# A change to a kernel

A Trainium2 kernel in raw Bass. Each change is traced through the code before it is run; then its result is given, and at the end why.

## The inputs

From the reference program:

~~~python
D_MODEL = 2048
BATCH = 1
SEQ = 512
DEPTH = 1
CHUNK = 64
EPS = 1e-6
SSM_WIDTH = D_MODEL // 4
SSM_GROUP = 16
SSM_GROUPS = SSM_WIDTH // SSM_GROUP
SSM_STATE = 64
MLSTM_WIDTH = D_MODEL - SSM_WIDTH
MLSTM_HEADS = 4
MLSTM_HEAD_DIM = MLSTM_WIDTH // MLSTM_HEADS
CONV_WIDTH = 4
PEER_HEADS = 8
PEER_QUERY_DIM = 256
PEER_NKEYS = 128
PEER_TOPK = 16
PEER_EXPERTS = PEER_NKEYS * PEER_NKEYS
PEER_TOKEN_BLOCK = 128
IN_SPLITS = (SSM_WIDTH, MLSTM_WIDTH, MLSTM_WIDTH, MLSTM_HEADS, MLSTM_HEADS, D_MODEL, D_MODEL)
IN_WIDTH = sum(IN_SPLITS)
IN_OFFSETS = tuple(int(o) for o in np.cumsum(IN_SPLITS)[:-1])
kernel_name = 'hybrid_s5_mlstm_peer_block'
~~~

The reference program's inputs, by name, type and shape:

~~~text
x: float32 [1, 512, 2048]
norm1_g: float32 [1, 2048]
w_in: float32 [1, 2048, 7688]
lam_re: float32 [1, 32, 64]
lam_im: float32 [1, 32, 64]
log_dt: float32 [1, 32]
b_re: float32 [1, 32, 64, 16]
b_im: float32 [1, 32, 64, 16]
c_re: float32 [1, 32, 16, 64]
c_im: float32 [1, 32, 16, 64]
d_skip: float32 [1, 512]
w_glu: float32 [1, 512, 4096]
conv_w: float32 [1, 4, 1536]
conv_b: float32 [1, 1536]
w_q: float32 [1, 4, 384, 384]
w_k: float32 [1, 4, 384, 384]
w_v: float32 [1, 4, 384, 384]
b_i: float32 [1, 4]
b_f: float32 [1, 4]
mh_gain: float32 [1, 1536]
mlstm_skip: float32 [1, 1536]
w_mlstm_out: float32 [1, 1536, 2048]
w_out: float32 [1, 2048, 2048]
norm2_g: float32 [1, 2048]
w_query: float32 [1, 2048, 2048]
key1: float32 [1, 8, 128, 128]
key2: float32 [1, 8, 128, 128]
expert_u: float32 [1, 16384, 2048]
expert_v: float32 [1, 16384, 2048]
norm_f_g: float32 [2048]
~~~

## The kernel

This version passes the check below. Parts that the changes do not touch are left out, as marked.

~~~python
from contextlib import ExitStack
import numpy as np
import concourse.bass as bass
from concourse import mybir
ALU = mybir.AluOpType
ACT = mybir.ActivationFunctionType
AX_X = mybir.AxisListType.X
F32 = mybir.dt.float32
F32R = mybir.dt.float32r
I32 = mybir.dt.int32
U32 = mybir.dt.uint32
P = 128
T = 512
D = 2048
KC = D // P
SSM_W, ML_W, HEADS, HD = 512, 1536, 4, 384
SC, MC, HC = SSM_W // P, ML_W // P, HD // P
TB = T // P
STATE, GROUP, GROUPS = 64, 16, 32
PH, NKEY, TOPK = 8, 128, 16
EPS = 1e-6
UNIT = 2048
U_SSM, U_XM, U_Z, U_GA, U_GB = 0, 4, 16, 28, 44
U_GLU, U_QKV, U_YB, U_WO = 60, 68, 76, 92
U_HEAD = 108
U_FILL = U_HEAD + 6 * PH
U_HOT = U_FILL + 4
GROUPS_E = 32
TD = T - P
BLOCKS = TD // 32
N_UP = 4 * GROUPS_E
N_FILL, N_HOT = 4 * PH, 4 * PH + 4
N_PLAIN = N_HOT + 4 * BLOCKS
U_PLAIN = U_HOT + 4 * BLOCKS
U_DOWN = U_FILL + N_UP - N_FILL
EARLY = GROUPS_E
U_PAIR = U_DOWN + 4 * (EARLY - 1)
N_STREAM = U_PAIR + 8 * (GROUPS_E - EARLY) + 4
GROUPS_D = GROUPS_E // 2
SLOTS = PH * TOPK
FIN_V = 11
TE = TD - P
G1 = 9
G2 = GROUPS_D - G1
J1 = 8 * G1
FIRST_COPIES = N_PLAIN // 4
BATCH1 = 32
def _counts(total, *parts):
    starts, at = [], 0
    for size, times in parts:
        for _ in range(times):
            starts.append((at, min(size, total - at)))
            at += starts[-1][1]
    assert at == total, at
    return starts
SLOTS1 = _counts(SLOTS, (3, N_UP - N_PLAIN - 8 + 4), (2, 4))
BATCHES1 = _counts(SLOTS, (BATCH1, SLOTS // BATCH1))
def _up_count(pairs):
# ... lines 59 to 64 stand in the diff
    return 16 * sum(size for _, size in ALL_BATCHES[b % 2:b + 1:2])
def _batch_of(batches, s):
    return next(b for b, (s0, size) in enumerate(batches) if s0 <= s < s0 + size)
O_GLU, O_QKV, O_YB, O_WO, O_UP = 60, 92, 132, 148, 164
V_G1, V_G2, V_GF, V_DSKIP, V_CW, V_CB, V_GAIN, V_SKIP = 0, 16, 32, 48, 52, 100, 112, 124
V_LRE, V_LIM, V_LDT, V_BI, V_BF, N_VEC = 136, 152, 168, 184, 185, 186
LOG2E, LN2_HI, LN2_LO = 1.4426950408889634, 0.693359375, -2.12194440e-4
ROUND = 12582912.0
HALF_PI = (1.5703125, 4.837512969970703125e-4, 7.54978995489188216e-8)
NEG_BIG = -3.0e38
S5_STEPS, ML_STEPS, PK_STEPS, PICK_STEPS = 99, 14, 73, 70
def build(nc, a, out_d):
    ctx = ExitStack()
    with ctx:
        base = (nc.sbuf_base + 63) // 64 * 64
        room = nc.sbuf_usable_end - base
        def S(name, shape, dt, kb):
            size = 4 * int(np.prod(shape[1:]))
            assert kb * 1024 + size <= room, (name, kb * 1024 + size, room)
            return nc.alloc_sbuf_tensor_at(name, shape, dt, offset=base + int(kb * 1024))
        def sem(name):
            return ctx.enter_context(nc.semaphore(name))
        raw = S("raw", [P, 2, UNIT], F32, 0)
        whi = S("whi", [P, 2, UNIT], F32R, 16)
        wlo = S("wlo", [P, 2, UNIT], F32R, 32)
        vec = S("vec", [P, N_VEC], F32, 202)
        ones = S("ones", [P, P], F32, 202.75)
        ones_r = S("ones_r", [P, P], F32R, 203.25)
        ident = S("ident", [P, P], F32, 203.75)
        tri = S("tri", [P, P], F32, 204.25)
        iota = S("iota", [P, P], F32, 204.75)
        rs = S("rs", [P, T], F32, 205.25)
        sq = S("sq", [P, 2, T], F32, 176)
        ms = S("ms", [P, T], F32, 180)
        nt = S("nt", [P, T], F32, 182)
        xt = S("xt", [P, 2, T], F32, 184)
        sqf = S("sqf", [P, 2, T], F32, 192)
        sq_sum = S("sq_sum", [P, T], F32, 200)
        hn_hi = S("hn_hi", [P, KC, T], F32R, 48)
        hn_lo = S("hn_lo", [P, KC, T], F32R, 80)
        x = S("x", [P, KC, T], F32, 112)
        uT = S("uT", [P, SC, T], F32, 144)
        stage = S("stage", [P, 2, T], F32, 152)
        cp = S("cp", [P, 2, 16, 32], F32, 156)
        craw = S("craw", [P, 2, 16, 32], F32, 160)
        wif = S("wif", [P, KC, 64], F32, 164)
        ust = S("ust", [P, SC, 2, T], F32R, 184)
        sk = S("sk", [P, 4, T], F32R, 144)
        b_raw = S("b_raw", [P, 4, 2, P], F32, 164)
        bk = S("bk", [P, 4, 2, P], F32R, 164)
        b_hi = S("b_hi", [P, 4, 2, P], F32R, 140)
        cc = S("cc", [P, 2, 4, 32], F32, 169)
        pc = S("pc", [P, 2, 9, 4], F32, 170)
        rc = S("rc", [P, 8], F32, 170.5)
        cw = S("cw", [P, 40, 16], F32, 171)
        stab = S("stab", [P, 2, 16, 32], F32, 160)
        ptab = S("ptab", [P, 2, 9, 16], F32, 174)
        gt = S("gt", [P, 4, T], F32, 184)
        gout = S("gout", [P, 3, T], F32, 192)
        tab = S("tab", [P, 2, 2, T], F32, 112)
        bus = S("bus", [P, 2, T], F32, 120)
        rin = S("rin", [P, 2, T], F32, 124)
        wst = S("wst", [P, 2, T], F32, 128)
        rout = S("rout", [P, 2, T], F32, 132)
        dtmp = S("dtmp", [P, 2, T], F32, 136)
        ptmp = S("ptmp", [P, 2, T], F32, 140)
        uc = S("uc", [P, T], F32, 198)
        xcs = S("xcs", [P, 2, 2, T], F32R, 120)
        xms = S("xms", [P, 2, 2, T], F32R, 132)
        cv = S("cv", [P, 2, T], F32, 128)
        y_hi = S("y_hi", [P, SC, T], F32R, 176)
        y_lo = S("y_lo", [P, SC, T], F32R, 184)
        sgt = S("sgt", [P, 2, T], F32, 112)
        vt = S("vt", [P, 2, T], F32, 116)
        sa = S("sa", [P, 2, T], F32, 132)
        xc_hi = S("xc_hi", [P, MC, T], F32R, 48)
        xc_lo = S("xc_lo", [P, MC, T], F32R, 72)
        q_hi = S("q_hi", [P, HC, T], F32R, 96)
        q_lo = S("q_lo", [P, HC, T], F32R, 102)
        k_hi = S("k_hi", [P, HC, T], F32R, 108)
        k_lo = S("k_lo", [P, HC, T], F32R, 114)
        v_hi = S("v_hi", [P, TB, HD], F32R, 120)
        v_lo = S("v_lo", [P, TB, HD], F32R, 126)
        p_hi = S("p_hi", [P, TB, T], F32R, 132)
        p_lo = S("p_lo", [P, TB, T], F32R, 140)
        m_bc = S("m_bc", [P, T], F32, 148)
        em_bc = S("em_bc", [P, T], F32, 150)
        sz = S("sz", [P, HC, T], F32, 158)
        hs = S("hs", [P, 2, T], F32, 164)
        xcf = S("xcf", [P, 2, T], F32, 168)
        pf = S("pf", [P, 2, T], F32, 172)
        xm_hi = S("xm_hi", [P, HC, T], F32R, 176)
        xm_lo = S("xm_lo", [P, HC, T], F32R, 182)
        ex = S("ex", [P, 2, T], F32, 188)
        hh = S("hh", [P, HC, T], F32, 192)
        rd = S("rd", [P, T], F32, 198)
        gcol = S("gcol", [P, TB], F32, 207.25)
        gh = S("gh", [P, HC, T], F32, 152)
        hs2 = S("hs2", [P, T], F32, 200)
        yb_hi = [S(f"yb_hi{i}", [P, ML_W], F32R, kb) for i, kb in enumerate((104, 116))]
        yb_lo = [S(f"yb_lo{i}", [P, ML_W], F32R, kb) for i, kb in enumerate((110, 122))]
        mg_hi = S("mg_hi", [P, KC, T], F32R, 96)
        mg_lo = S("mg_lo", [P, KC, T], F32R, 128)
        yal = S("yal", [P, 2, T], F32, 160)
        sbl = S("sbl", [P, 2, T], F32, 164)
        mt = S("mt", [P, 2, T], F32, 168)
        xres = S("xres", [P, 2, T], F32, 172)
        h2 = S("h2", [P, KC, T], F32, 48)
        t_hi = S("t_hi", [P, KC, T], F32R, 96)
        t_lo = S("t_lo", [P, KC, T], F32R, 128)
        key_both = S("key_both", [P, 2, PH, 2, NKEY], F32R, 160)
        key_hi, key_lo = key_both[:, 0], key_both[:, 1]
        scs = S("scs", [P, 2, T], F32, 184)
        key_raw = S("key_raw", [P, PH, 2, NKEY], F32, 188)
        qq_hi = S("qq_hi", [P, 2, T], F32R, 80)
        qq_lo = S("qq_lo", [P, 2, T], F32R, 84)
        tq = S("tq", [P, 2, T], F32, 176)
        tw = S("tw", [P, 256], F32, 196)
        v12 = S("v12", [P, 2, TB, TOPK], F32, 197)
        i12u = S("i12u", [P, 2, TB, TOPK], U32, 197.5)
        i12 = S("i12", [P, 2, TB, TOPK], F32, 198)
        cand = S("cand", [P, TB, TOPK, TOPK], F32, 88)
        eq = S("eq", [P, TB * TOPK, TOPK], F32, 92)
        tv = S("tv", [P, TB, TOPK], F32, 198.5)
        pos = S("pos", [P, TB, TOPK], U32, 198.75)
        ab_u = S("ab_u", [P, 2, TB, TOPK], U32, 199)
        ab = S("ab", [P, 2, TB, TOPK], F32, 199.5)
        ge = S("ge", [P, TB, TOPK], F32, 200)
        gz = S("gz", [P, 2, TB], F32, 200.25)
        slot = S("slot", [P, 3, TB, PH, TOPK], F32, 176)
        sgl = S("sgl", [P, 2, T], F32, 192)
        slot_t = S("slot_t", [P, 2, T], F32, 82)
        gate_hi = S("gate_hi", [P, T], F32R, 80)
        gate_lo = S("gate_lo", [P, T], F32, 86)
        hot_i = S("hot_i", [P, 2, 8, P], F32R, 48)
        hot_j = S("hot_j", [P, 2, 8, P], F32, 56)
        hot_jg = S("hot_jg", [P, 2, 8, 2, P], F32R, 64)
        gst = S("gst", [P, 2, P, 32], F32, 160)
        gl = S("gl", [P, 2, TD], F32, 196)
        gg = S("gg", [P, 2, 6144], F32, 80)[:, :, 0:BLOCKS * 256].rearrange("p r (n w) -> p r n w", w=256)
        act_room = S("act_room", [P, 2, 14336], F32R, 92)[:, :, 6144:14336]
        actb = act_room[:, :, 0:16 * TD].rearrange("p r (a j t) -> p r a j t", a=2, t=TD)
        acts = act_room[:, :, 0:16 * TE].rearrange("p r (a j t) -> p r a j t", a=2, t=TE)
        idx_f = S("idx_f", [P, 4, SLOTS], F32, 88)
        tok = S("tok", [P, 1], F32, 90)
        idx_v = S("idx_v", [P, 4, SLOTS], U32, 92)
        idx_e = S("idx_e", [P, SLOTS], U32, 94)
        gate3 = S("gate3", [P, SLOTS], F32, 94.5)
        el = S("el", [P, SLOTS], F32, 95)
# ... lines 214 to 219 stand in the diff
        tok1 = S("tok1", [P, 1], F32, 90.25)
        idx_v1 = S("idx_v1", [P, SLOTS], U32, 90.5)
        idx_e1 = S("idx_e1", [P, SLOTS], U32, 91)
        gate1 = S("gate1", [P, SLOTS], F32, 91.5)
        el1 = S("el1", [P, SLOTS], F32, 88)
        ac1 = S("ac1", [P, SLOTS], F32, 88.5)
        sql = S("sql", [P, 4, T], F32, 140)
        hg = S("hg", [P, KC - FIN_V, T], F32, 148)
        fin = S("fin", [P, KC, T], F32, 104)
        def bank(name):
            return ctx.enter_context(nc.psum_tensor(name, [P, T], F32))
        mm = [bank("mm0"), bank("mm1")]
        sb_ = [bank("sc0"), bank("sc1")]
        dn, st = bank("dn"), bank("st")
        pv = [bank("pv0"), bank("pv1")]
        heads_out = [pv[0], pv[1], st]
        qkv_bank = [mm[0], mm[1], sb_[0], sb_[1], mm[0], mm[1], mm[0], mm[1], mm[0], mm[1]]
        bank_parts = [b[:].rearrange("p (t a j) -> p t a j", t=2, a=2) for b in (pv[0], pv[1], sb_[0], sb_[1])]
        vo = [pv[0], pv[1], sb_[0], sb_[1]]
        vo2 = [vo, [mm[0], mm[1], dn, st]]
        halves1 = [b[:, TE * i:TE * i + TE] for b in vo2[0] + vo2[1] for i in range(2)]
        key_bank = [[sb_[0], sb_[1]], [dn, st]]
        hsq = (hs[:, 0, :], hs[:, 1, :], hs2[:])
        eqs = (eq[:], cand[:].rearrange("p b k a -> p (b k) a"))
        spill = nc.dram_tensor("spill", (44, P, T), F32).ap()
        xm_d = nc.dram_tensor("xm_d", (MC, 2, P, T), F32R).ap()
        xc_d = nc.dram_tensor("xc_d", (MC, 2, P, T), F32R).ap()
        u_d = nc.dram_tensor("u_d", (SC, 2, P, T), F32R).ap()
        uf_d = nc.dram_tensor("uf_d", (SC, P, T), F32).ap()
        ya_d = nc.dram_tensor("ya_d", (KC, P, T), F32).ap()
        ev_d = nc.dram_tensor("ev_d", (NKEY * NKEY, D), F32).ap()
        gates_d = nc.dram_tensor("gates_d", (3, HEADS, T), F32).ap()
        h2_d = nc.dram_tensor("h2_d", (P, KC, T), F32).ap()
        up_d = nc.dram_tensor("up_d", (N_UP, P, T), F32).ap()
        up1_d = nc.dram_tensor("up1_d", (N_PLAIN, P, P), F32).ap()
        g_d = nc.dram_tensor("g_d", (BLOCKS, P, P, 32), F32).ap()
        raw_in = [sem("raw_in0"), sem("raw_in1")]
        hi_done, lo_done = sem("hi_done"), sem("lo_done")
        proj_done, proj_free = sem("proj_done"), sem("proj_free")
        vec_in, x_in = sem("vec_in"), [sem(f"x_in{i}") for i in range(4)]
        wif_in, craw_in = sem("wif_in"), sem("craw_in")
        const_done = sem("const_done")
        sq_done, qsum_done, ssq_done, rt_done = sem("sq_done"), sem("qsum_done"), sem("ssq_done"), sem("rt_done")
        xn_done, ahi_done, sqa_done, u3_done = sem("xn_done"), sem("ahi_done"), sem("sqa_done"), sem("u3_done")
        alo_done = [sem("alo_done0"), sem("alo_done1")]
        stage_out = [sem("stage_out0"), sem("stage_out1")]
        if_done, ge_sem, gates_done, gates_out = sem("if_done"), sem("ge_sem"), sem("gates_done"), sem("gates_out")
        small_done, chunk_done = sem("small_done"), sem("chunk_done")
        u_moved, sk_in, bk_done = sem("u_moved"), sem("sk_in"), sem("bk_done")
        bu_done, bus_done, tab_done, rot_done = sem("bu_done"), sem("bus_done"), sem("tab_done"), sem("rot_done")
        scan_done, out_r_done, out_i_done = sem("scan_done"), sem("out_r_done"), sem("out_i_done")
        cm_done, yp_done, yg_done, yhi_done, ylo_done = sem("cm_done"), sem("yp_done"), sem("yg_done"), sem("yhi_done"), sem("ylo_done")
        sg_done, ya_done = sem("sg_done"), sem("ya_done")
        sa_in, ya_out = [sem("sa_in0"), sem("sa_in1")], [sem("ya_out0"), sem("ya_out1")]
        xm_in, sz_in, bcst_in = sem("xm_in"), sem("sz_in"), sem("bcst_in")
        cv_done, silu_done, xchi_done, xclo_done = sem("cv_done"), sem("silu_done"), sem("xchi_done"), sem("xclo_done")
        xm_out = [sem("xm_out0"), sem("xm_out1")]
        xc_out, xc_in = [sem("xc_out0"), sem("xc_out1")], [sem("xc_in0"), sem("xc_in1")]
        xmhi_done, xmlo_done = sem("xmhi_done"), sem("xmlo_done")
        qkv_hi_done = sem("qkv_hi_done")
        s_done, en_done, ex_done = sem("s_done"), sem("en_done"), sem("ex_done")
        pf_done, phi_done, plo_done = sem("pf_done"), sem("phi_done"), sem("plo_done")
        den_done, pv_done, pv_free, hz_done = sem("den_done"), sem("pv_done"), sem("pv_free"), sem("hz_done")
        mu_done, hc_done, hsq_done, var_done = sem("mu_done"), sem("hc_done"), sem("hsq_done"), sem("var_done")
        xs_done, hf_done, hfhi_done, hflo_done = sem("xs_done"), sem("hf_done"), sem("hfhi_done"), sem("hflo_done")
        yl_in = [sem("yl_in0"), sem("yl_in1")]
        mt_done, mghi_done, mglo_done = sem("mt_done"), sem("mghi_done"), sem("mglo_done")
        xr_in = [sem("xr_in0"), sem("xr_in1")]
        key_in, khi_done, klo_done = sem("key_in"), sem("khi_done"), sem("klo_done")
        qp_done, qhi_done, qlo_done = sem("qp_done"), sem("qhi_done"), sem("qlo_done")
        sco_done, sco_free = sem("sco_done"), sem("sco_free")
        gsub_done, gexp_done, eqm_done, slot_done = sem("gsub_done"), sem("gexp_done"), sem("eqm_done"), sem("slot_done")
        eq_done = sem("eq_done")
        tr_done, trc_done = sem("tr_done"), sem("trc_done")
        glo_done, hotj_done, hot_done = sem("glo_done"), sem("hotj_done"), sem("hot_done")
        hot_used, gcopy_done, gps_free = sem("hot_used"), sem("gcopy_done"), sem("gps_free")
        gst_out = [sem("gst_out0"), sem("gst_out1")]
        up_out, up_in = [sem("up_out0"), sem("up_out1")], [sem("up_in0"), sem("up_in1")]
        h2_copied, g_in = sem("h2_copied"), sem("g_in")
        gated_done, acthi_done, actlo_done = sem("gated_done"), sem("acthi_done"), sem("actlo_done")
        v_done, v_free, half_done = sem("v_done"), sem("v_free"), sem("half_done")
        el_in, ac_done, acc_done = [sem("el_in0"), sem("el_in1")], sem("ac_done"), sem("acc_done")
        gv_in = [sem(f"gv_in{i}") for i in range(4)]
# ... lines 303 to 315 left out
        def _(sp):
# ... lines 317 to 347 left out
            for g in range(GROUPS_D - 1):
                for v in range(8):
# ... lines 350 to 355 left out
                    if v in GATE_STEPS and g + 2 < GROUPS_D:
                        sp.wait_ge(gated_done, 8 * g + 9)
                        nb = (BLOCKS if g + 2 >= G1 else TE // 32) // 4
                        piece = GATE_STEPS.index(v)
# ... lines 360 to 378 left out
        def _(pool):
# ... lines 380 to 390 left out
            pool.affine_select(out=ident[:], in_=ident[:], compare_op=ALU.not_equal, fill=1.0, base=0,
                               pattern=[[-1, P]], channel_multiplier=1).then_inc(const_done, 1)
            pool.affine_select(out=tri[:], in_=tri[:], compare_op=ALU.is_ge, fill=0.0, base=0,
                               pattern=[[1, P]], channel_multiplier=-1).then_inc(const_done, 1)
            pool.iota(iota[:], [[1, P]], base=0, channel_multiplier=0,
# ... lines 396 to 521 left out
            def add_square(r, d, buf, b):
                pool.wait_ge(qsum_done, (KC + 1) * r + d + 1)
                pool.wait_ge(sq_done, KC * (r + 1) + d + 1)
                pool.tensor_tensor(sq_sum[:], sq_sum[:], buf[:, b, :], ALU.add).then_inc(qsum_done, 1)
# ... lines 526 to 528 left out
                for b in range(2):
                    add_square(0, 2 * p + b, sq, b)
                    pool.wait_ge(proj_free, O_WO + 2 * p + b + 1)
                    pool.dma_start(xres[:, b, :], a["xT"][:, 2 * p + b + 2, :]).then_inc(xr_in[b], 16)
            for b in range(2):
                add_square(0, KC - 2 + b, sq, b)
            def next_lo(m, k):
                nm, nk = (m, 1) if k == 0 else (m + 1, 0)
                pool.wait_ge(hi_done, 2 * nm + nk + 1)
                pool.tensor_tensor(wlo[:, nk, :], raw[:, nk, :], whi[:, nk, :].bitcast(F32), ALU.subtract)\
                    .then_inc(lo_done, 1)
            pool.wait_ge(proj_free, O_UP)
            pool.dma_start(h2_d, h2[:]).then_inc(h2_copied, 16)
            pool.wait_ge(khi_done, 1)
            pool.wait_ge(lo_done, U_HEAD + 4)
            pool.tensor_tensor(key_lo, key_raw[:], key_hi.bitcast(F32), ALU.subtract).then_inc(klo_done, 1)
            def indices(hd):
                for r in range(2):
                    pool.wait_ge(eq_done, 2 * hd + r + 1)
                    for tb in range(TB):
                        e = eqs[r][:, tb * TOPK:(tb + 1) * TOPK, :]
                        last = pool.tensor_tensor(
                            e, e, i12[:, r, tb, :].unsqueeze(1).to_broadcast([P, TOPK, TOPK]), ALU.mult)
                    last.then_inc(eqm_done, 1)
            def head_lo(hd, units):
                for n in units:
                    next_lo(U_HEAD // 2 + 3 * hd + n // 2, n % 2)
            head_lo(0, range(3, 6))
            with pool.Fori(1, PH) as hd:
                head_lo(hd, (0, 1))
                indices(hd - 1)
                head_lo(hd, (2, 3, 4, 5))
            next_lo(U_FILL // 2, 0)
            indices(PH - 1)
            for jj in (1, 2, 3):
                next_lo((U_FILL + jj) // 2, jj % 2)
            ups_flat = up_d.rearrange("n p (t o) -> (n p t) o", o=1)
            ups1_flat = up1_d[0:J1].rearrange("n p (t o) -> (n p t) o", o=1)
            gg_src = g_d.rearrange("n i (g j) t -> g i n (j t)", j=8)
            def activation1(s):
                if s >= SLOTS:
                    return
                b = _batch_of(BATCHES1, s)
                if b >= 2 and s == BATCHES1[b][0]:
                    pool.wait_ge(ac_done, b - 1)
                pool.indirect_dma_start(el1[:, s:s + 1], None, ups1_flat,
                                        bass.IndirectOffsetOnAxis(ap=idx_e1[:, s:s + 1], axis=0))\
                    .then_inc(el_in[b % 2], 16)
            def rows1(s):
                if s >= 4:
                    pool.wait_ge(acc_done, s - 3)
                pool.indirect_dma_start(gv1[s % 4][:], None, ev_d,
                                        bass.IndirectOffsetOnAxis(ap=idx_v1[:, s:s + 1], axis=0),
                                        bounds_check=J1 * P - 1, oob_is_err=False).then_inc(gv_in[s % 4], 16)
            pool.wait_ge(small_done, 2)
            for k in range(2):
                pool.wait_ge(up_out[k], _up_count(J1 // 2))
            for s in range(2 * BATCH1):
                activation1(s)
            pool.wait_ge(hot_used, 8 + 16 * BLOCKS)
            for b in range(2):
                pool.wait_ge(gst_out[b], 16 * (BLOCKS // 2))
            pool.wait_ge(ev_out, 16 * N_UP)
            for s in range(4):
                rows1(s)
            pool.dma_start(gg[:, 0, 0:TE // 32, :], gg_src[0][:, 0:TE // 32, :]).then_inc(g_in, 16)
            for s in range(4, SLOTS):
                rows1(s)
                activation1(s - 4 + 2 * BATCH1)
            pool.wait_ge(acc_done, SLOTS)
            def load_residual(q):
                pool.dma_start(h2[:, 4 * q:4 * q + 4, :], h2_d[:, 4 * q:4 * q + 4, :]).then_inc(h2_copied, 16)
            pool.wait_ge(proj_done, O_UP + N_UP)
            def activation(s):
                if s >= SLOTS:
                    return
                b = _batch_of(SLOTS2, s)
                if s == SLOTS2[b][0]:
                    pool.wait_ge(ac_done, NB1 + b - 1)
                pool.indirect_dma_start(el[:, s:s + 1], None, ups_flat,
# ... lines 609 to 631 stand in the diff
                add_square(1, d, sqf, d % 2)
            pool.wait_ge(small_done, 3)
            for d in range(FIN_V, KC):
                pool.wait_ge(hg_done, d - FIN_V + 1)
                pool.tensor_tensor(fin[:, d, :], hg[:, d - FIN_V, :], rs[:], ALU.mult).then_inc(finp_done, 1)
        @block.scalar
        def _(act):
            def met():
                act.wait_ge(const_done, 4)
            def split_hi(m, k, free=None):
                act.wait_ge(raw_in[k], 16 * m + 16)
                if free is not None:
                    act.wait_ge(*free)
                act.activation(whi[:, k, :], raw[:, k, :], ACT.Copy).then_inc(hi_done, 1)
            def next_hi(m, k, free):
                nm, nk = (m, 1) if k == 0 else (m + 1, 0)
                split_hi(nm, nk, free)
            def root(r):
                act.wait_ge(ms_done, r + 1)
                act.activation(rs[:], ms[:], ACT.Abs_reciprocal_sqrt).then_inc(rt_done, 1)
            act.wait_ge(const_done, 4)
            act.activation(ones_r[:], ones[:], ACT.Copy).then_inc(const_done, 1)
            g1 = vec[:, V_G1:V_G1 + KC]
            act.wait_ge(vec_in, 16)
            for d in range(KC):
                p = d // 2
                if d % 4 == 0:
                    act.wait_ge(x_in[d // 4], 16)
                act.activation(hn_hi[:, d, :], x[:, d, :], ACT.Copy, scale=g1[:, d:d + 1]).then_inc(ahi_done, 1)
                if p >= 2 and d % 2 == 0:
                    act.wait_ge(ssq_done, 2 * p - 2)
                act.activation((sq, sqf)[p % 2][:, d % 2, :], x[:, d, :], ACT.Square).then_inc(sq_done, 1)
                if d == 3:
                    split_hi(0, 0)
            split_hi(0, 1)
            root(0)
            split_hi(1, 0, (proj_done, 1))
            split_hi(1, 1, (proj_done, 2))
            split_hi(2, 0, (proj_done, 3))
            for d in range(KC):
                act.wait_ge(xn_done, d + 1)
                if d < KC - 1:
                    act.wait_ge(u3_done, d + 1)
                else:
                    act.wait_ge(proj_done, SC)
                act.activation(hn_hi[:, d, :], x[:, d, :], ACT.Copy).then_inc(ahi_done, 1)
            act.wait_ge(proj_free, SC)
            def spilled(m, k, func):
                next_hi(m, k, (proj_done, 2 * m + k))
                act.wait_ge(proj_done, 2 * m + k + 1)
                act.wait_ge(stage_out[k], 16 * (m - U_Z // 2))
                act.activation(stage[:, k, :], mm[k][:], func).then_inc(proj_free, 1)
                act.wait_ge(proj_free, 2 * m + k + 1)
                act.dma_start(spill[2 * m + k - U_Z], stage[:, k, :]).then_inc(stage_out[k], 16)
            def conv_high(n, k):
                act.wait_ge(cv_done, n + 1)
                act.activation(cv[:, k, :], cv[:, k, :], ACT.Silu).then_inc(silu_done, 1)
                met()
                act.wait_ge(silu_done, n + 1)
                act.wait_ge(xc_out[k], 16 * (n // 2))
                act.activation(xcs[:, k, 0, :], cv[:, k, :], ACT.Copy).then_inc(xchi_done, 1)
            def mlstm_tile(m, k, first=False):
                n = 2 * (m - U_XM // 2) + k
                next_hi(m, k, (proj_done, 2 * m + k))
                if not first:
                    conv_high(n - 1, 1 - k)
                act.wait_ge(proj_done, 2 * m + k + 1)
                act.wait_ge(xm_out[k], 16 * (m - U_XM // 2))
                act.activation(stage[:, k, :], mm[k][:], ACT.Copy).then_inc(xmhi_done, 1)
                act.activation(xms[:, k, 0, :], mm[k][:], ACT.Copy).then_inc(proj_free, 1)
            mlstm_tile(U_XM // 2, 0, first=True)
            mlstm_tile(U_XM // 2, 1)
            with act.Fori(U_XM // 2 + 1, U_Z // 2) as m:
                for k in range(2):
                    mlstm_tile(m, k)
            conv_high(MC - 1, 1)
            ev_dst = ev_d.rearrange("(g i j) (q c) -> g q i j c", i=P, j=4, q=4)
            def gather_rows(g, q):
                act.dma_start(ev_dst[g, q], a["stream"][U_DOWN + 4 * g + q].rearrange("i (j c) -> i j c", j=4))\
                    .then_inc(ev_out, 16)
# ... lines 712 to 758 left out
            def tail_squares(h, buf):
                for c in range(HC):
                    act.wait_ge(hc_done, 3 * h + c + 1)
                    act.activation(hsq[c], buf[:, c, :], ACT.Square).then_inc(hsq_done, 1)
# ... lines 763 to 765 left out
            def tail_high(h, buf, blocks=range(HC)):
                for c in blocks:
                    met()
                    act.wait_ge(hf_done, 3 * h + c + 1)
                    act.activation(xc_hi[:, 3 * h + c, :], buf[:, c, :], ACT.Copy).then_inc(hfhi_done, 1)
# ... lines 771 to 996 left out
        def _(dve):
# ... lines 998 to 1026 left out
            def norm_mean(r, sums=st):
                dve.wait_ge(ssq_done, KC + r)
                dve.tensor_scalar(ms[:], sums[:], 1.0 / D, EPS, ALU.mult, ALU.add).then_inc(ms_done, 1)
# ... lines 1030 to 1145 left out
            def conv(n, k):
                one, count = stepper(ml_step, 3 * n)
# ... lines 1148 to 1252 left out
            with dve.Fori(0, SC) as c:
                one, count = stepper(s5_step, S5_STEPS * c)
# ... lines 1255 to 1311 left out
                assert count[0] == S5_STEPS, count
# ... lines 1313 to 1321 left out
            def centre(h, buf):
                dve.wait_ge(mu_done, h + 1)
                for c in range(HC):
                    dve.scalar_tensor_tensor(buf[:, c, :], st[:], -1.0 / HD, gh[:, c, :], ALU.mult, ALU.add)\
# ... lines 1326 to 1332 left out
            def finished_low(h, buf):
                for c in range(HC):
                    dve.wait_ge(hfhi_done, 3 * h + c + 1)
                    dve.tensor_tensor(xc_lo[:, 3 * h + c, :], buf[:, c, :], xc_hi[:, 3 * h + c, :].bitcast(F32),
                                      ALU.subtract).then_inc(hflo_done, 1)
            def gain(one, h, buf):
                for c in range(HC):
                    one(dve.scalar_tensor_tensor(buf[:, c, :], buf[:, c, :], cols(V_GAIN, MC)[:, 3 * h + c, :], rs[:],
                                                 ALU.mult, ALU.mult), wait=c == HC - 1)
            def skip(h, c, buf):
                dve.wait_ge(xs_done, 3 * h + c + 1)
                dve.scalar_tensor_tensor(buf[:, c, :], xcf[:, c % 2, :], cols(V_SKIP, MC)[:, 3 * h + c, :],
                                         buf[:, c, :], ALU.mult, ALU.add).then_inc(hf_done, 1)
# ... lines 1346 to 1426 left out
            one, count = stepper(ml_step, 3 * MC)
# ... lines 1428 to 1576 left out
            one, count = stepper(pk_step, 0)
            picks(one, 0)
            assert count[0] == PICK_STEPS, count
            with dve.Fori(1, PH) as hd:
                one, count = stepper(pk_step, PICK_STEPS + PK_STEPS * (hd - 1))
# ... lines 1582 to 1584 left out
                assert count[0] == PK_STEPS, count
            one, count = stepper(pk_step, PICK_STEPS + PK_STEPS * (PH - 1))
# ... lines 1587 to 1595 left out
            step(dve.scalar_tensor_tensor(idx_f[:, 0, :], j_g, float(NKEY), i_g, ALU.mult, ALU.add))
            step(dve.scalar_tensor_tensor(idx_e[:], idx_f[:, 0, :], float(T), tok[:].to_broadcast([P, SLOTS]),
                                          ALU.mult, ALU.add))
            def row_index(out, i_s, j_s):
                step(dve.tensor_scalar(idx_f[:, 1, :], j_s, 1.5, 0.25, ALU.subtract, ALU.mult))
                step(dve.tensor_scalar(idx_f[:, 1, :], idx_f[:, 1, :], ROUND, None, ALU.add))
                step(dve.tensor_scalar(idx_f[:, 1, :], idx_f[:, 1, :], -ROUND, None, ALU.add))
                step(dve.scalar_tensor_tensor(idx_f[:, 2, :], idx_f[:, 1, :], 508.0, j_s, ALU.mult, ALU.add))
                step(dve.scalar_tensor_tensor(out, i_s, 4.0, idx_f[:, 2, :], ALU.mult, ALU.add))
            row_index(idx_v[:, 0, :], i_g, j_g)
            step(dve.tensor_copy(gate3[:], gate_g))
            i_cols, j_cols = (slot_t[:, v, :].rearrange("p (n w) -> p n w", w=8) for v in range(2))
            g_cols = gate_hi[:].bitcast(F32).rearrange("p (n w) -> p n w", w=8)
            iota_b = iota[:].unsqueeze(1).to_broadcast([P, 8, P])
            dve.wait_ge(h2_copied, 16)
            lo_cols = gate_lo[:].rearrange("p (n w) -> p n w", w=8)
            def hot_rows(n8, b):
                dve.wait_ge(hot_used, 4 * n8 + 4)
                dve.tensor_tensor(hot_j[:, b, :, :], iota_b, j_cols[:, n8, :].unsqueeze(2).to_broadcast([P, 8, P]),
                                  ALU.is_equal).then_inc(hotj_done, 1)
                dve.tensor_tensor(hot_i[:, b, :, :], iota_b, i_cols[:, n8, :].unsqueeze(2).to_broadcast([P, 8, P]),
                                  ALU.is_equal)
                dve.wait_ge(hotj_done, n8 + 1)
                dve.tensor_tensor(hot_jg[:, b, :, 0, :], hot_j[:, b, :, :],
                                  g_cols[:, n8, :].unsqueeze(2).to_broadcast([P, 8, P]), ALU.mult)
                dve.tensor_tensor(hot_jg[:, b, :, 1, :], hot_j[:, b, :, :],
                                  lo_cols[:, n8, :].unsqueeze(2).to_broadcast([P, 8, P]), ALU.mult)\
                    .then_inc(hot_done, 1)
            def gather(n8, s2, s):
                for b in range(4):
                    dve.wait_ge(gcopy_done, 4 * n8 + b + 1)
                    part = gst[:, s2, :, 8 * s + 2 * b:8 * s + 2 * b + 2]
                    dve.tensor_tensor(part, part, bank_parts[b][:, :, 1, :].rearrange("p t j -> p j t"), ALU.add)\
                        .then_inc(gps_free, 1)
            dve.sem_inc(gps_free, 4)
            dve.wait_ge(glo_done, 1)
            dve.wait_ge(lo_done, U_HOT + 1)
            hot_rows(0, 0)
            gate_1, i_1, j_1 = (slot[:, v, TB - 2, :, :].rearrange("p h k -> p (h k)") for v in range(3))
            step(dve.tensor_scalar(tok1[:], tok[:], -float(TD), None, ALU.add))
            step(dve.tensor_scalar(idx_f[:, 3, :], j_1, float(J1 - 1), None, ALU.min))
            step(dve.scalar_tensor_tensor(idx_f[:, 0, :], idx_f[:, 3, :], float(NKEY), i_1, ALU.mult, ALU.add))
            step(dve.scalar_tensor_tensor(idx_e1[:], idx_f[:, 0, :], float(P), tok1[:].to_broadcast([P, SLOTS]),
                                          ALU.mult, ALU.add))
            row_index(idx_v1[:], i_1, j_1)
            step(dve.tensor_tensor(idx_f[:, 0, :], j_1, idx_f[:, 3, :], ALU.is_equal))
            dve.tensor_tensor(gate1[:], idx_f[:, 0, :], gate_1, ALU.mult).then_inc(small_done, 1)
            with dve.Fori(0, BLOCKS // 2 - 1) as r:
                for i in range(8):
                    m = U_HOT // 2 + 4 * r + i // 2
                    next_lo(m, i % 2)
                    hot_rows(8 * r + i + 1, (i + 1) % 2)
                    gather(8 * r + i, i // 4, i % 4)
            for i in range(8):
                r = BLOCKS // 2 - 1
                next_lo(U_HOT // 2 + 4 * r + i // 2, i % 2)
                if i < 7:
                    hot_rows(8 * r + i + 1, (i + 1) % 2)
                gather(8 * r + i, i // 4, i % 4)
            def gate(par, v, n, wide):
                nb = BLOCKS if wide else TE // 32
                g3 = gl[:, v % 2, 0:32 * nb].rearrange("p (n t) -> p n t", n=nb)
                dve.tensor_tensor(g3, g3, gg[:, par, 0:nb, :].rearrange("p n (j t) -> p n j t", j=8)[:, :, v, :],
                                  ALU.mult).then_inc(gated_done, 1)
            def act_low(par, v, n, wide):
                dst, width = (actb, TD) if wide else (acts, TE)
                dve.wait_ge(acthi_done, n + 1)
                dve.tensor_tensor(dst[:, par, 1, v, :], gl[:, v % 2, 0:width], dst[:, par, 0, v, :].bitcast(F32),
                                  ALU.subtract).then_inc(actlo_done, 1)
            def down_lo(g, v):
                split_lo((U_DOWN + v + 1) // 2 + 4 * g, (v + 1) % 2)
            def add_down(g, q):
                for b in range(4):
                    dve.wait_ge(v_done, 16 * (g - G1) + 4 * q + b + 1)
                    dve.tensor_tensor(h2[:, 4 * q + b, 0:TD], h2[:, 4 * q + b, 0:TD], vo2[q % 2][b][:, 0:TD],
                                      ALU.add).then_inc(v_free, 1)
            def add_first(q):
                dve.wait_ge(half_done, 8 * (G1 - 1) + 2 * q + 2)
                for b in range(4):
                    ins = dve.tensor_tensor(h2[:, 4 * q + b, 0:TE], h2[:, 4 * q + b, 0:TE], halves1[4 * q + b], ALU.add)
# ... lines 1676 to 1688 stand in the diff
                dve.wait_ge(el_in[b % 2], _el_count(b))
                dve.tensor_tensor(ac1[:, s0:s0 + size], el1[:, s0:s0 + size], gate1[:, s0:s0 + size], ALU.mult)\
                    .then_inc(ac_done, 1)
                dve.wait_ge(ac_done, b + 1)
            def weights(b):
                s0, size = SLOTS2[b]
                dve.wait_ge(el_in[(NB1 + b) % 2], _el_count(NB1 + b))
                dve.tensor_tensor(ac[:, s0:s0 + size], el[:, s0:s0 + size], gate3[:, s0:s0 + size], ALU.mult)\
                    .then_inc(ac_done, 1)
                dve.wait_ge(ac_done, len(BATCHES1) + b + 1)
            def early_slots(i):
                for s in range(SLOTS1[i][0], SLOTS1[i][0] + SLOTS1[i][1]):
                    for b, (s0, _) in enumerate(BATCHES1):
                        if s == s0:
                            weights1(b)
                    weigh(s, True)
            def add_gathered(n, t0):
                for b in range(4):
                    dve.wait_ge(acct_done, 4 * n + b + 1)
                    dve.tensor_tensor(h2[:, 4 * b:4 * b + 4, t0:t0 + P], h2[:, 4 * b:4 * b + 4, t0:t0 + P],
                                      vo2[0][b][:].rearrange("p (d t) -> p d t", t=P), ALU.add).then_inc(acct_free, 1)
            def down_group(g):
                s0, size = SLOTS2[g - 1] if g else (0, 0)
                for v in range(8):
                    down_lo(g, v)
                    if v == 0:
                        dve.wait_ge(gn_in, 16 + 64 * g)
                    dve.wait_ge(up_in[v % 2], 64 + 64 * g + 16 * (v // 2) + 16)
                    gate((g + 1) % 2, v, 8 * g + 8 + v, g + 1 >= G1)
                    act_low(g % 2, v, 8 * g + 8 + v, g + 1 >= G1)
                    if g == G1 and v == 3:
                        add_gathered(0, TE)
                        dve.wait_ge(acct_free, 4)
                    if v % 2 == 1 and g == G1 - 1:
                        if v == 1:
                            dve.wait_ge(h2_copied, 80)
                        add_first(v // 2)
                    if v % 2 == 1 and g >= G1:
                        add_down(g, v // 2)
                    if v == 0 and size:
                        weights(g - 1)
                    for s in range(s0 + size * v // 8, s0 + size * (v + 1) // 8):
                        weigh(s, False)
            dve.tensor_scalar(zero_r[:], ident[:], 0.0, None, ALU.mult)
            for b in range(2):
                dve.wait_ge(gst_out[b], 16 * (BLOCKS // 2))
            for i in range(N_UP - N_PLAIN - 8):
                next_lo(U_PLAIN // 2 + i // 2, i % 2)
                early_slots(i)
            dve.wait_ge(g_in, 16)
            for v in range(8):
                next_lo(U_DOWN // 2 - 4 + v // 2, v % 2)
                dve.wait_ge(up_in[v % 2], 16 * (v // 2) + 16)
                gate(0, v, v, False)
                early_slots(N_UP - N_PLAIN - 8 + v)
                act_low(1, v, v, False)
            for g in range(GROUPS_D - 1):
                down_group(g)
            last, size = SLOTS2[-1]
            for v in range(8):
                if v < 7:
                    down_lo(GROUPS_D - 1, v)
                if v == 0:
                    weights(len(SLOTS2) - 1)
                if v < 2:
                    for s in range(last + size * v // 2, last + size * (v + 1) // 2):
                        weigh(s, False)
                if v == 3:
                    add_gathered(1, TD)
                if v % 2 == 1:
                    add_down(GROUPS_D - 1, v // 2)
            dve.wait_ge(v_free, 8 + 16 * G2)
            norm_scale(2, pv[0])
            dve.sem_inc(small_done, 1)
            step(dve.tensor_scalar(pv[1][:], rs[:], 1.0, None, ALU.mult))
            for d in range(FIN_V):
                dve.scalar_tensor_tensor(fin[:, d, :], h2[:, d, :], vec[:, V_GF + d:V_GF + d + 1], pv[1][:],
                                         ALU.mult, ALU.mult).then_inc(fin_done, 1)
        @block.tensor
        def _(pe):
# ... lines 1769 to 2113 left out
            def gathered(n, sums):
                pe.wait_ge(acc_done, SLOTS * (n + 1))
# ... lines 2116 to 2121 left out
            for v in range(8):
                if v == 3:
                    gathered(0, acc1)
# ... lines 2125 to 2130 left out
            for v in range(8):
                if v == 3:
                    gathered(1, acc)
# ... lines 2134 to 2202 left out
def kernel(**inputs):
# ... lines 2204 to 2224 left out
    return np.ascontiguousarray(y.transpose(2, 1, 0)).reshape(1, T, D)
~~~

## The check

Each version is built for the chip and then run in the instruction-level simulator with its race detector on. The run must end, and the outputs must be finite and agree with the reference within bounds. A version can fail by a data race, a semaphore race, a deadlock, NaN or inf, wrong values, a read of memory that it has not written, or a refusal by the build. The simulator fills memory that was never written with NaN and refuses most reads of bytes that still belong to an earlier tile. The race detector takes semaphore waits and drains, with what follows from them, as order. Queue order serves between TensorE's matmuls and transposes, except in the row-tile case below; on another engine it does not order a compute instruction's write after an earlier compute instruction's read, whatever the distance. It also counts as data races, when nothing orders them, two engines on one PSUM bank and 32-partition quadrant, reads included; two matmuls from different row tiles of one tiling mode into one bank and quadrant; and two Pool instructions in which different Q7 cores both read or both write the same 16 partitions, the cores being counted from each operand's start partition. A wait on an engine's compute instruction covers its earlier compute instructions. Most reads of SBUF or PSUM bytes last written under another tensor's name are refused, padding included.

## Change 1, to the kernel above

~~~diff
--- before.py
+++ after.py
@@ -59,6 +59,8 @@
     return 16 * pairs + 16 * min(pairs, N_PLAIN // 2)
 SLOTS2 = _counts(SLOTS, (6, 4), (7, 4), (12, 6), (4, 1))
 GATE_STEPS = (2, 4, 6, 7)
+DEEP = sum(size for _, size in SLOTS2[:4])
+BUFFER2 = [s % 4 if s < DEEP else s % 3 for s in range(SLOTS)]
 NB1 = len(BATCHES1)
 ALL_BATCHES = BATCHES1 + SLOTS2
 def _el_count(b):
@@ -214,6 +216,7 @@
         ac = S("ac", [P, SLOTS], F32, 95.5)
         acc = S("acc", [P, D], F32, 96)
         gv = [S(f"gv{i}", [P, D], F32, kb) for i, kb in enumerate((140, 148, 156))]
+        gv.append(S("gv3", [P, D], F32, 48))
         gv1 = [S(f"gv1_{i}", [P, D], F32, kb) for i, kb in enumerate((48, 56, 64, 72))]
         acc1 = S("acc1", [P, D], F32, 164)
         zero_r = S("zero_r", [P, P], F32R, 199)
@@ -609,23 +612,23 @@
                                         bass.IndirectOffsetOnAxis(ap=idx_e[:, s:s + 1], axis=0))\
                     .then_inc(el_in[(NB1 + b) % 2], 16)
             def rows(s):
-                if s >= 3:
-                    pool.wait_ge(acc_done, SLOTS + s - 2)
-                pool.indirect_dma_start(gv[s % 3][:], None, ev_d,
-                                        bass.IndirectOffsetOnAxis(ap=idx_v[:, 0, s:s + 1], axis=0))\
-                    .then_inc(gv_in[s % 3], 16)
-            for s in range(3):
+                b = BUFFER2[s]
+                if b in BUFFER2[:s]:
+                    pool.wait_ge(acc_done, SLOTS + s - BUFFER2[:s][::-1].index(b))
+                pool.indirect_dma_start(gv[b][:], None, ev_d,
+                                        bass.IndirectOffsetOnAxis(ap=idx_v[:, 0, s:s + 1], axis=0)).then_inc(gv_in[b], 16)
+            for s in range(4):
                 rows(s)
             for k in range(2):
                 pool.wait_ge(up_out[k], _up_count(N_UP // 2))
-            lead = 2 * SLOTS2[1][1]
+            lead = 2 * SLOTS2[1][1] + 2
             for s in range(lead):
                 activation(s)
-            for s in range(3, SLOTS):
+            for s in range(4, SLOTS):
                 rows(s)
-                activation(s - 3 + lead)
-                if s >= 12 and s % 8 == 4 and s < 44:
-                    load_residual((s - 12) // 8)
+                activation(s - 4 + lead)
+                if s >= DEEP + 4 and (s - DEEP) % 4 == 0 and s < DEEP + 20:
+                    load_residual((s - DEEP - 4) // 4)
             pool.wait_ge(gated_done, N_UP)
             pool.memset(sq_sum[:], 0.0).then_inc(qsum_done, 1)
             for d in range(KC - 4):
@@ -1676,13 +1679,15 @@
                     if b % 2 == 1:
                         ins.then_inc(v_free, 1)
             def weigh(s, early):
-                buf, sum_, col_, base, nbuf = (gv1, acc1, ac1, 0, 4) if early else (gv, acc, ac, SLOTS, 3)
-                dve.wait_ge(gv_in[s % nbuf], 16 * ((0 if early else SLOTS // 4) + s // nbuf + 1))
+                buf, sum_, col_, base = (gv1, acc1, ac1, 0) if early else (gv, acc, ac, SLOTS)
+                b = s % 4 if early else BUFFER2[s]
+                fills = s // 4 + 1 if early else SLOTS // 4 + BUFFER2[:s + 1].count(b)
+                dve.wait_ge(gv_in[b], 16 * fills)
                 if s == 0:
                     dve.tensor_scalar(sum_[:], buf[0][:], col_[:, 0:1], None, ALU.mult).then_inc(acc_done, 1)
                 else:
                     dve.wait_ge(acc_done, base + s)
-                    dve.scalar_tensor_tensor(sum_[:], buf[s % nbuf][:], col_[:, s:s + 1], sum_[:], ALU.mult, ALU.add)\
+                    dve.scalar_tensor_tensor(sum_[:], buf[b][:], col_[:, s:s + 1], sum_[:], ALU.mult, ALU.add)\
                         .then_inc(acc_done, 1)
             def weights1(b):
                 s0, size = BATCHES1[b]
~~~

### Trace

1. The diff, hunk by hunk.
 - Constants: `DEEP` is the sum of the first four `SLOTS2` sizes. `BUFFER2` gives each late slot its buffer.
 - Buffers: a fourth, `gv3`, is `[P, D]` F32 at 48 KiB.
 - Pool: `rows` takes its buffer, wait and semaphore from `BUFFER2`. Four rows go first, `lead` becomes `2 * SLOTS2[1][1] + 2`, the loop starts at 4, and `load_residual` moves to other slots.
 - Vector: `weigh` chooses its buffer and its `gv_in` count by `BUFFER2`.

2. Constants. `_counts(SLOTS, (6, 4), (7, 4), (12, 6), (4, 1))` totals 24 + 28 + 72 + 4 = 128, in 15 batches. They start at 0, 6, 12, 18, 24, 31, 38, 45, 52, 64, 76, 88, 100, 112, 124. `DEEP` is 24. `BUFFER2` is 0,1,2,3 repeated through slot 23, then s % 3, so 24→0, 25→1, 26→2, 27→0. No buffer is skipped at the seam.

3. Does `rows` wait for the right earlier use? `BUFFER2[:s][::-1].index(b)` is the distance back minus one, so the previous slot is s − 1 − index. Its `weigh` raises `acc_done` to SLOTS + s − index, which is the value waited for.
 - Slot 3: buffer 3 is unused, no wait. Slot 4: index 3, wait 129, slot 0 done.
 - Slot 24: index 3, wait 149, slot 20 done. Slot 26: wait 151, slot 22 done. Slot 27: index 2, wait 153, slot 24 done.
 - Slot 127: buffer 1, previous 124, wait 253.
 Each matches.

4. `gv_in` counts. Early slots fill each of the four semaphores 128 / 4 = 32 times, so 512. Late `weigh(3)` waits `gv_in[3]` for 16 · 33 = 528, and `rows(3)` adds its 16 to that semaphore. `weigh(23)` counts six 3s and waits 608. `weigh(24)` counts buffer 0 at 0, 4, 8, 12, 16, 20, 24: seven, so 624. Can two fills of one semaphore be in flight? `rows` waits for the earlier slot's `weigh`, which itself waited for that fill's full count, so no. The Trainium skill's DMA page warns about exactly such sharing of one semaphore by transfers in flight, and here each has its own slot.

5. Who owns bytes 48–56 KiB when `rows(3)` writes? `gv3` is 2048 · 4 = 8 KiB, exactly the range of `gv1_0`, and inside `h2` (48–80) it is `h2[:, 0:4, :]`.
 - The last early use of `gv1_0` is slot 124. Pool has `pool.wait_ge(acc_done, SLOTS)` before the late phase, so that read and its fill are done.
 - `hot_i` there was retired before the early rows by `pool.wait_ge(hot_used, 8 + 16 * BLOCKS)`.
 - The copy of `h2` to `h2_d` was awaited by `dve.wait_ge(h2_copied, 16)` ahead of `hot_rows`.
 - `acts`/`actb` occupy 116–140 and 172–196, and `gg` 80–92 and 104–116. Neither reaches 48.
 The gather writes whole rows under the name `gv3`, with no bounds check that could skip a row, and `weigh` reads under the same name after `gv_in[3]`. That suspicion closes.

6. Does the residual reload overwrite `gv3` too soon? The condition `s >= 28 and (s - 24) % 4 == 0 and s < 44` gives s = 28, 32, 36, 40 and q = 0, 1, 2, 3: four loads. Before `load_residual(0)`, `rows(28)` has buffer 1 with previous slot 25 and waits `acc_done` for 154. `acc_done` is raised in order, because each `weigh` waits for `base + s`, so 154 covers `weigh(23)`, the last read of `gv3` (152), and transitively its fill. Later slots use only buffers 0–2. The reload covers all 8 KiB, so `h2` is read under its own name. Loads 1–3 fall on `gv1_1` to `gv1_3`, retired by `acc_done` 128.

7. Is the reload in time, and can it deadlock? `down_group(8)` waits `h2_copied` for 80 = 16 + 4 · 16 at v = 1, before `add_first`. By then groups 1–7 have weighed slots 0–44. `rows(40)` needs slot 37 (`acc_done` 166), finished in group 6. Activation starts met on the way are slot 38 at s = 28 (waiting for `weights(4)`) and slot 45 at s = 35 (waiting for `weights(5)`, group 6). All come before group 8, so Pool reaches the fourth load.

8. The longer lead: `lead` = 14. `activation(12)` opens batch 2 and waits `ac_done` for 4 + 2 − 1 = 5, that is `weights(0)`, in group 1 at v = 0. Can Vector get there with Pool halted? Group 0 has size 0 and weighs nothing. `weights(0)` needs slots 0–5, issued already: `_el_count(4)` = 16 · (32 + 32 + 6) = 1120. Rows 0–3 are out, so `weigh(0)` runs, and Pool goes on to `rows(4)`, needed only later in group 1. No cycle.

9. The general trip. In the loop, trip s issues activation s + 10; the first is 14, following 13, and from s = 118 the slot is ≥ 128 and returns. At s = 8, slot 18 waits `ac_done` 6, `weights(1)`, needing slots 0–5 weighed; rows 0–8 are out. For 12-slot batches: Vector at the start S needs activations through S + 11. Pool can stall at `rows(S + 3)`, having issued through (S + 2) + 10 = S + 12. That suffices with one to spare. A stall at a batch start c waits for `weights(c − 2)`; rows issued reach S_c − 10, while S_{c−2} − 1 is needed, and two batches span at least 12. The last start, 124, at s = 114, waits `weights(12)` (slots 100–111), and rows through 114 are out.

10. `el_in` parity: batch b uses semaphore b % 2, and a batch's first gather waits for the weights two batches before. Two batches therefore never fill one semaphore together, even with slots 12 and 13 issued early. `el` columns are distinct per slot, and all gathers still follow the unchanged `up_out` waits. The four early rows still follow the `ev_out` wait.

11. Vector operands: the first late slot uses `buf[0]`, and `BUFFER2[0]` is 0. Each later `scalar_tensor_tensor` takes an SBUF F32 buffer, a `[P, 1]` column and `sum_`, whose previous write is awaited. All start at partition 0, as `gv3` does, so the Vector page's different-quadrant hang does not arise. The use of `h2` by left-out Scalar and TensorE lines in the second phase cannot be checked.

12. Weighing. The riskiest access is the gather into `gv3` over bytes shared with `gv1_0` and the reloaded `h2`. It is closed before by `pool.wait_ge(acc_done, SLOTS)` and after by `rows(28)`'s wait for 154. Counts, leads and reload timing agree on first, middle and last trips. The forecast is a pass.

Verdict before the run: it passes the check (chance of passing: 91 in 100).

### Result

The version passed the check. It also gave the right result on a Trainium2 chip.

## Why change 1 passed

A near version deadlocked:

~~~text
DeadlockException: Deadlock detected!
simulate(): machine quiescent with 7 timeline(s) still parked — deadlock:
  Core 0: DVE waits for PL, PL waits for DVE.
  The program has branches, so an instruction said to be still to come may never run.
  Core 0: DVE is stuck at I-10787 (TensorTensor, kernel.py:1701): el_in0 (Sem229) is 1616 and must be >= 1632. PL I-3029 (DMACopy, kernel.py:611) would add 16, but comes 3 instructions after I-3025, where PL is stuck; 28 more instructions would add to it.
[cut]
~~~

From that version to this one:

~~~diff
--- before.py
+++ after.py
@@ -622,5 +622,5 @@
             for k in range(2):
                 pool.wait_ge(up_out[k], _up_count(N_UP // 2))
-            lead = 2 * SLOTS2[1][1]
+            lead = 2 * SLOTS2[1][1] + 2
             for s in range(lead):
                 activation(s)
~~~

The tightest place is how far Pool's element gathers run ahead of its row gathers. `weights(b)` needs every element of its batch before the batch's first `weigh`. Pool issues `rows(s)` before `activation(s - 4 + lead)`, and from slot 24 on three buffers rotate, so `rows(S + 3)` waits for `weigh(S)` of a batch starting at S. By then Pool has issued elements through S + 2 − 4 + `lead`, and a 12-slot batch needs S + 11.

With `lead = 2 * SLOTS2[1][1]`, 12, that reaches S + 10, one short. The near run shows it. Vector needs `el_in0` at 1632, which is 16 · (32 + 32 + 6 + 6 + 7 + 7 + 12), the total through `weights(8)`, slots 52 to 63. It stands at 1616, so one element is missing, likely slot 63. Its gather comes in trip 55, behind `rows(55)`, which waits for `weigh(52)`, which waits for `weights(8)`. The message's 28 further increments match the later even batches, 12 + 12 + 4.

With `+ 2`, element 63 is issued in trip 53, whose row gather waits only for `weigh(50)`, in the batch before. The reach is S + 12. The code before this change had `activation(s - 3 + lead)` with 12, reaching exactly S + 11. The rule comes from the code; the message confirms the cycle.

The trace in hindsight. The forecast was right. Step 9 decided it: "having issued through (S + 2) + 10 = S + 12" against a need of S + 11. With the near version's 12 the same sum gives S + 10, which is the deadlock reported. The recounted values hold: waits 129, 149, 151, 153 and 253; `gv_in` 528, 608 and 624; `_el_count(4)` 1120; residual loads at 28, 32, 36 and 40. Step 12 named the `gv3` bytes as the riskiest access, while the narrowest margin was the one in step 9. Step 11 left open the Scalar and TensorE use of `h2` on left-out lines; the pass settles that for the simulator, and the chip gave the right result too.

To carry over. When a prefetch loop's start or buffer count changes, recount, for the largest batch, the last element issued before the row gather that waits on that batch's first use; one missing element is a deadlock.
